# A change to a kernel

A Trainium2 kernel in raw Bass. Each change is traced through the code before it is run; then its result is given, and at the end why.

## The inputs

From the reference program:

~~~python
D_MODEL = 1024
BATCH = 1
SEQ = 512
DEPTH = 1
DEC_BATCH = 8
DEC_SEQ = 4
PAST_LEN = 4096
PAGE_SIZE = 128
W_MIX = 512
N_BRANCH = 4
RG_BLOCKS = 8
RG_BLOCK = W_MIX // RG_BLOCKS
RG_CONV = 4
RG_C = 8.0
CONF_CONV = 31
POOL_WINDOWS = (2, 4, 8, 16)
POOL_GROUPS = len(POOL_WINDOWS)
POOL_GW = W_MIX // POOL_GROUPS
POOL_BUF = max(POOL_WINDOWS) - 1
SC_CONV = 3
D_FF = -(-8 * D_MODEL // (3 * 256)) * 256
IN_COLS = 8 * W_MIX + N_BRANCH * D_MODEL
ALPHA = (2 * DEPTH) ** 0.25
BETA = (8 * DEPTH) ** -0.25
LN_EPS = 1e-5
kernel_name = "hybrid_rglru_conformer_pool_shortconv_decode_step"
~~~

The reference program's inputs, by name, type and shape:

~~~text
x_prompt: float32 [1, 512, 1024]
x_sample: float32 [8, 4, 1024]
state_rglru_h: float32 [1, 8, 512]
state_rglru_conv: float32 [1, 8, 3, 512]
state_conformer_conv: float32 [1, 8, 30, 512]
state_pool: float32 [1, 8, 15, 512]
state_shortconv: float32 [1, 8, 2, 512]
w_in: float32 [1, 1024, 8192]
rg_conv_w: float32 [1, 4, 512]
rg_conv_b: float32 [1, 512]
rg_w_a: float32 [1, 8, 64, 64]
rg_b_a: float32 [1, 512]
rg_w_x: float32 [1, 8, 64, 64]
rg_b_x: float32 [1, 512]
rg_lambda: float32 [1, 512]
cf_conv_w: float32 [1, 31, 512]
cf_conv_b: float32 [1, 512]
cf_ln_g: float32 [1, 512]
cf_ln_b: float32 [1, 512]
pool_w: float32 [1, 4, 128, 128]
pool_scale: float32 [1, 512]
sc_conv_w: float32 [1, 3, 512]
w_branch: float32 [1, 4, 512, 1024]
w_out: float32 [1, 1024, 1024]
ln1_g: float32 [1, 1024]
ln1_b: float32 [1, 1024]
w_ff_gate: float32 [1, 1024, 2816]
w_ff_up: float32 [1, 1024, 2816]
w_ff_down: float32 [1, 2816, 1024]
ln2_g: float32 [1, 1024]
ln2_b: float32 [1, 1024]
~~~

## The kernel

This version passes the check below. Parts that the changes do not touch are left out, as marked.

~~~python
from contextlib import ExitStack
import concourse.bass as bass
from concourse import mybir
F32 = mybir.dt.float32
F32R = mybir.dt.float32r
ALU = mybir.AluOpType
ACT = mybir.ActivationFunctionType
ds = bass.ds
P = 128
D = 1024
W = 512
SEQ = 512
B, T = 8, 4
NT = SEQ + B * T
HALF = NT // 2
FF = 2816
KD, KW, KF = D // P, W // P, FF // P
RING = 4
RG_TAPS, CF_TAPS, SC_TAPS, POOL_BUF = 4, 31, 3, 15
ALPHA = 2.0 ** 0.25
EPS = 1e-5
# ... lines 22 to 28 left out
QUADS = KF - 2
U_DOWN = U_FF + 4
LANDED_Q = U_FF // RING + 1
DOWN_SPLIT = (8, 8, KF - 16)
U_END = U_DOWN + 3 * KD
T_FF = U_OUT // 2
T_DOWN = T_FF + 2
# ... lines 36 to 40 left out
V_CFG, V_CFLB, V_PSC = V_CFB + 1, V_CFB + 2, V_CFB + 3
# ... lines 42 to 46 left out
        self.eng, self.sem, self.base, self.local = eng, sem, 0, 0
        self.start = 0
    def link(self, ins):
        ins.then_inc(self.sem, 1)
        self.local += 1
        return self.base + self.local
    def after(self, value):
        self.eng.wait_ge(self.sem, value)
# ... lines 55 to 64 left out
def build(nc, i_, o_):
    with ExitStack() as ctx:
        def sem(name):
            return ctx.enter_context(nc.semaphore(name))
        CH = NT * 4
# ... lines 70 to 86 left out
        x_hi = new("x_hi", [P, KD, NT], F32R)
        x_lo = new("x_lo", [P, KD, NT], F32R)
        raw = [new(f"raw{s}", [P, 8, P], F32) for s in range(RING)]
        w_hi = [new(f"w_hi{s}", [P, 8, P], F32R) for s in range(RING)]
        w_lo = [new(f"w_lo{s}", [P, 8, P], F32R) for s in range(RING)]
        at_f = take(KD * CH)
        at_s = take(4 * CH)
        ident = new("ident", [P, P], F32)
# ... lines 95 to 103 left out
        bn_mv = new("bn_mv", [P, SEQ // P + 1, 2], F32)
        bn_rs = new("bn_rs", [P, SEQ // P + 1, 2], F32)
# ... lines 106 to 108 left out
        S = [at(f"scr{j}", [P, NT], F32, at_s + j * CH) for j in range(4)]
# ... lines 110 to 130 left out
        Y_D, Y_C, Y_A = y
# ... lines 132 to 143 left out
        h_lo = at("h_lo", [P, KF, NT], F32R, at_r + KF * CH)
# ... lines 145 to 147 left out
        def h_hi(k):
            return h_hi_a[:, k, :] if k < KD else h_hi_b[:, k - KD, :]
        NTILE = SEQ // P
        at_k = at_r + (KF - KD) * CH
        r_tok = at("r_tok", [P, NTILE, D], F32, at_k)
        assert at_k + 4 * NTILE * D <= at_r + KF * CH
        at_t = at_r + 2 * KF * CH
        rs_tok = at("rs_tok", [B * T, D], F32, at_t)
        g_row = at("g_row", [P, D], F32, at_t + 4 * D)
        b_row = at("b_row", [P, D], F32, at_v)
# ... lines 158 to 178 left out
        def landed(q):
            half = q // 2 if isinstance(q, int) else q[0] + q[1] // 2
# ... lines 181 to 189 left out
        ln_tok = at("ln_tok", [32, P], F32, at_i + 4 * D + 16 * W)
        sm_raw = at("sm_raw", [P, 12, P], F32, at_i + 4 * D + 16 * W + 4 * P)
        assert at_i + 4 * D + 16 * W + 4 * P + 48 * P <= at_y + 6 * KW * CH
        PAD_A, PAD_B, PAD_C, PAD_D = RG_TAPS - 1, CF_TAPS - 1, POOL_BUF, SC_TAPS - 1
# ... lines 194 to 199 left out
        def padded(w):
            return w + SEQ + B * (w + T)
# ... lines 202 to 207 left out
        win = [pad("win0", padded(PAD_C)),
               at("win1", [P, padded(PAD_C)], F32, at_st + 4 * 9 * P)]
        assert at_st + 4 * 9 * P + 4 * padded(PAD_C) <= at_u + 5 * CH
        main = ctx.enter_context(nc.psum_tensor("main", [P, 4, 512], F32))
        aux = ctx.enter_context(nc.psum_tensor("aux", [P, 4, 512], F32))
        def slot(s):
# ... lines 214 to 219 stand in the diff
            return ap.rearrange("p (h n) -> p h n", h=2)
        def steps(ap):
            return ap.rearrange("p (b t) -> p b t", b=B)
        def pr(buf, w, first, n=SEQ):
            return buf[:, first:first + n]
        def sa(buf, w, first, n=T, b0=0, b1=B):
            return steps(buf[:, w + SEQ:w + SEQ + B * (w + T)])[:, b0:b1, first:first + n]
# ... lines 227 to 239 left out
        unit_done = sem("unit_done")
        tile_out = [sem("tile_out0"), sem("tile_out1")]
# ... lines 242 to 258 left out
        r_ready, rsq_ready, stat_done = sem("r_ready"), sem("rsq_ready"), sem("stat_done")
# ... lines 260 to 272 left out
            sem(f"p{j}_done") for j in range(1, 8))
        kept_1_ready, kept_2_ready, kept_5_ready = map(sem, ("kept_1_ready", "kept_2_ready", "kept_5_ready"))
        c11_ready, c12_ready, c22_ready = map(sem, ("c11_ready", "c12_ready", "c22_ready"))
        gate_1_ready, gate_2_ready = sem("gate_1_ready"), sem("gate_2_ready")
        hid_1_ready, hid_2_ready = sem("hid_1_ready"), sem("hid_2_ready")
        rows_turned, rows_out = sem("rows_turned"), sem("rows_out")
# ... lines 279 to 285 stand in the diff
        w_out = i_["w_out"].rearrange("a (k p) n -> p (a k) n", p=P)
        w_g = i_["w_ff_gate"].rearrange("a (k p) n -> p (a k) n", p=P)
        w_u = i_["w_ff_up"].rearrange("a (k p) n -> p (a k) n", p=P)
        w_d = i_["w_ff_down"].rearrange("a (k p) n -> p (a k) n", p=P)
        x_p = i_["x_prompt"].rearrange("a (j p) d -> p (a j) d", p=P)
        x_s = i_["x_sample"].rearrange("b t d -> (b t) d")
        o_x = o_["y_prompt"].rearrange("a (j p) d -> p (a j) d", p=P)
        o_s = o_["y_sample"].rearrange("b t d -> (b t) d")
# ... lines 294 to 299 left out
        def _(sp):
            nc.disable_value_cache = True
            def unit(u, s, src):
                if not (isinstance(u, int) and u < RING):
                    sp.wait_ge(w_lo_ready, u - (RING - 1))
                sp.dma_start(raw[s][:, 0:src.shape[1], :], src).then_inc(raw_landed[s], 16)
# ... lines 306 to 333 left out
            for dst, src in small:
                sp.dma_start(dst, src).then_inc(small_landed, 16)
# ... lines 336 to 361 left out
            sp.dma_start(rows2(o_["sample_h"]), h_rows[1:1 + B, :]).then_inc(stored, 16)
# ... lines 363 to 369 left out
            for q in range(2):
                sp.wait_ge(w_lo_ready, U_FF + 2 * q + 2)
                for j, w in enumerate((w_g, w_u)):
                    sp.dma_start(raw[2 * q + j][:, :, :], w[:, :, (q + 2) * P:(q + 3) * P])\
                      .then_inc(raw_landed[2 * q + j], 16)
            with sp.Fori(1, QUADS // 2) as i:
                for p in range(2):
                    sp.wait_ge(right_lo_ready, i * 2 + (p - 1))
                    for j, w in enumerate((w_g, w_u)):
                        sp.dma_start(raw[2 * p + j][:, :, :], w[:, :, ds(i * (2 * P) + (p + 2) * P, P)])\
                          .then_inc(raw_landed[2 * p + j], 16)
            for m in range(KD):
                k = 0
                for part, n in enumerate(DOWN_SPLIT):
                    j = 3 * m + part
                    if j < RING:
                        sp.wait_ge(right_lo_ready, QUADS - 1 + j // 2)
                    if j == 2 * RING:
                        sp.wait_ge(stored, 2 * 16)
                        sp.wait_ge(p4_done, QUADS)
                        for dst, name in ((g_row, "ln2_g"), (b_row, "ln2_b")):
# ... lines 391 to 402 stand in the diff
            sp.wait_ge(tails_stored, 1 + 9 * 16 * KW)
            nc.disable_value_cache = False
        @block.gpsimd
        def _(pool):
            pool.memset(ident[:, :], 0.0).then_inc(consts, 1)
            pool.wait_ge(consts, 1)
            pool.affine_select(out=ident[:, :], in_=ident[:, :], compare_op=ALU.not_equal, fill=1.0,
# ... lines 410 to 417 left out
            pool.memset(bn_mv[:, :, :], 1.0).then_inc(bn_zero, 1)
# ... lines 419 to 423 left out
            def lo(u, s, n):
                pool.wait_ge(w_hi_ready, u + 1)
                pool.tensor_tensor(w_lo[s][:, 0:n, :], raw[s][:, 0:n, :], w_hi[s][:, 0:n, :].bitcast(F32),
# ... lines 427 to 437 left out
            def window_step(c, step):
                if step == 0:
                    pool.wait_ge(tails_taken, c + 1)
                    after(link(pool.tensor_copy(sa(cin_pad, PAD_C, 0, PAD_C), steps(poolT[:, c, :]))))
                    pool.wait_ge(tile_out[1], c * 4 + 4)
                sh, lost = 1 << step, (2 << step) - 1
                src = cin_pad if step == 0 else win[(step - 1) % 2]
# ... lines 445 to 505 left out
            def x1_lo(h, k):
                cols = slice(h * HALF, (h + 1) * HALF)
                pool.wait_ge(x1_hi_ready, h * KD + k + 1)
                pool.tensor_tensor(x_lo[:, k, cols], merged[:, k, cols], x_hi[:, k, cols].bitcast(F32),
# ... lines 510 to 523 left out
                if m < RING - 2:
                    lo(U_FF + m, m, 8)
            for m in range(RING - 2, RING):
                lo(U_FF + m, m, 8)
            for k in range(KD):
                x1_lo(1, k)
            with pool.Fori(0, KD // 4) as i:
# ... lines 531 to 538 stand in the diff
                pool.tensor_tensor(t, t, b_row[:, cols], ALU.add).then_inc(pool_rows, 1)
        @block.scalar
        def _(act):
            def hi(u, s):
                count = (u // RING) * 16 + 16 if isinstance(u, int) else u_quot(u, s)
                if isinstance(u, int) and u >= U_DOWN:
                    count += QUADS // 2 * 16
                act.wait_ge(raw_landed[s], count)
                act.activation(w_hi[s][:, :, :], raw[s][:, :, :], ACT.Copy).then_inc(w_hi_ready, 1)
# ... lines 548 to 550 left out
            act.activation(x_hi[:, :, SEQ:NT], aux[:, 3, 0:256].rearrange("p (k n) -> p k n", k=KD),
                           ACT.Copy).then_inc(x_hi_ready, 1)
            hi(0, 0)
            for k in range(KD):
                act.wait_ge(turned, k + 2)
                bank = (main, aux)[k // 4]
                act.activation(x_hi[:, k, 0:SEQ], bank[:, k % 4, :], ACT.Copy).then_inc(x_hi_ready, 1)
            hi(1, 1)
            for g in range(2):
                act.wait_ge(turned, KD + 3 + g)
                act.activation(confT[:, 2 * g:2 * g + 2, :],
                               aux[:, 1 + g, 0:480].rearrange("p (c n) -> p c n", c=2), ACT.Copy)\
                   .then_inc(conf_ready if g == 0 else tile_out[1], 1)
# ... lines 564 to 569 left out
            act.activation(sm_hi[:, :, :], sm_raw[:, :, :], ACT.Copy).then_inc(sm_hi_ready, 1)
            def in_tile(idx, c):
                kind = IN_ORDER[idx]
                u = c * 8 + idx
                act.wait_ge(unit_done, u + 1)
                ps = slot(idx % 2)
                out_sem = tile_out[idx % 2]
                if kind == B_VAL:
                    act.wait_ge(glu_made, c + 1)
                    act.activation(halves(b_val[:, :]), ps, ACT.Copy).then_inc(out_sem, 1)
                elif kind == B_GATE:
                    act.activation(halves(b_sig[:, :]), ps, ACT.Sigmoid).then_inc(out_sem, 1)
                elif kind == D_C:
                    act.activation(halves(d_c[:, :]), ps, ACT.Copy).then_inc(out_sem, 1)
                elif kind == D_B:
                    act.wait_ge(db_used, c + 1)
                    act.activation(halves(d_b[:, :]), ps, ACT.Copy).then_inc(out_sem, 1)
# ... lines 587 to 596 left out
                elif kind == A_GATE:
                    act.activation(halves(agate[:, c, :]), ps, ACT.Copy).then_inc(out_sem, 1)
                hi(u + RING, idx % RING)
            def pack_tails(c):
                act.wait_ge(cin_used, c + 2)
                act.wait_ge(ax_used, c + 2)
                for (buf, w, n0, n1) in ((glu_pad, PAD_B, 0, 240), (cin_pad, PAD_C, 240, 360),
                                         (ax_pad, PAD_A, 360, 384), (dch_pad, PAD_D, 384, 400)):
                    ins = act.activation(steps(packed[:, n0:n1]), sa(buf, w, T, w), ACT.Copy)
                ins.then_inc(rows_packed, 1)
            def store_tails(c):
# ... lines 608 to 611 left out
                act.activation(st_short[:, :], aux[0:40, 0, 3 * P:4 * P], ACT.Copy).then_inc(tails_out, 1)
                act.wait_ge(tails_out, c + 2)
                cols = ds(c * P, P)
                for dst, r0, r1, src in (
# ... lines 616 to 621 left out
                    act.dma_start(rows3(o_[dst])[r0:r1, cols], src).then_inc(tails_stored, 16)
# ... lines 623 to 633 left out
            def gate(u, s, mm):
                act.wait_ge(unit_done, u + 1)
                act.activation(halves(sig[mm][:, :]), slot(0), ACT.Sigmoid).then_inc(tile_out[0], 1)
                hi(u + RING, s)
            def used(u, s):
                act.wait_ge(unit_done, u + 1)
                hi(u + RING, s)
            def side(j):
                if j < KW:
                    act.wait_ge(side_done, j + 1)
                    act.activation(halves(pool_t[:, j, :]), aslot(j % 2), ACT.Copy,
                                   scale=miscT[:, j, V_PSC:V_PSC + 1]).then_inc(side_out, 1)
                    act.wait_ge(side_out, j + 1)
                    act.activation(Y_C[:, j, :], pool_t[:, j, :], ACT.Copy).then_inc(yc_ready, 1)
                elif j % 2:
                    c = (j - KW) // 2
                    act.wait_ge(side_done, j + 1)
                    for s, dst, b in ((0, th, V_BA), (1, igate, V_BX)):
                        act.activation(halves(dst[:, c, :]), aslot(s), ACT.Sigmoid,
                                       bias=miscT[:, c, b:b + 1]).then_inc(side_out, 1)
            def pairs(q, i, tails=False, jobs=False, deviation=False):
# ... lines 655 to 665 left out
                if deviation:
                    act.wait_ge(bvar_ready, 1)
                    act.activation(b_std[:, :], b_std[:, :], ACT.Sqrt).then_inc(bstd_ready, 1)
                if q == 2:
                    act.wait_ge(bnorm_ready, i + 1)
                    act.activation(S[3][:, :], S[2][:, :], ACT.Sigmoid).then_inc(bsig_ready, 1)
# ... lines 672 to 680 left out
            act.wait_ge(tile_out[1], U_MIX // 2 + 2)
# ... lines 682 to 714 left out
            def affine(h, chunks):
                def part(buf, k):
                    return buf[:, k, h * HALF:(h + 1) * HALF]
                def x1_hi(k):
                    act.wait_ge(affine_ready, h * KD + k + 1)
                    act.activation(part(x_hi, k), part(merged, k), ACT.Copy).then_inc(x1_hi_ready, 1)
                for k in chunks:
                    act.wait_ge(norm_ready, h * KD + k + 1)
                    act.activation(part(merged, k), part(merged, k), ACT.Identity, scale=lnT[:, k:k + 1],
                                   bias=lnT[:, 8 + k:9 + k]).then_inc(affine_ready, 1)
# ... lines 725 to 727 left out
            for m in range(KD):
                if m < RING:
                    act.wait_ge(raw_landed[m], ((U_OUT + RING) // RING) * 16 + 16)
                    act.activation(wx_hi[m][:, :, :], raw[m][:, :, :], ACT.Copy).then_inc(w_hi_ready, 1)
                square(0, m)
            for m in range(KD):
                if m < RING:
                    act.wait_ge(unit_done, U_OUT + m + 1)
# ... lines 736 to 743 left out
            def x_sum_high(j):
                act.wait_ge(x_sum_ready, j + 1)
                act.activation(x_sum_hi[:, j, :, :], x_sum[:, j, :, :], ACT.Copy).then_inc(x_sum_hi_ready, 1)
            def left_high(q, p):
# ... lines 748 to 750 left out
                else:
                    act.wait_ge(unit_done, U_FF + 2 * q + 1)
                act.activation(w_hi[2 * p][:, :, :], raw[2 * p][:, :, :], ACT.Copy).then_inc(left_hi_ready, 1)
            def right_high(q, p):
# ... lines 755 to 757 left out
                else:
                    act.wait_ge(unit_done, U_FF + 2 * q + 2)
                act.activation(w_hi[2 * p + 1][:, :, :], raw[2 * p + 1][:, :, :], ACT.Copy)\
                   .then_inc(right_hi_ready, 1)
            def sum_high(q, p, j):
                act.wait_ge((t1_ready, t2_ready, t4_ready)[j], nth(q, 1))
                act.activation(w_sum_hi[p][j][:, :, :], w_sum[p][j][:, :, :], ACT.Copy).then_inc(t_hi_ready, 1)
            def keep_1(q, p):
# ... lines 766 to 768 left out
                act.activation(kept_1[:, :], main[:, p, 0:HALF], ACT.Copy).then_inc(kept_1_ready, 1)
            def keep_5(q, p):
# ... lines 771 to 773 left out
                act.activation(kept_5[:, :], main[:, 2 + p, 0:HALF], ACT.Copy).then_inc(kept_5_ready, 1)
            def keep_2(q, p):
# ... lines 776 to 778 left out
                act.activation(kept_2[:, :], main[:, p, 0:HALF], ACT.Copy).then_inc(kept_2_ready, 1)
# ... lines 780 to 782 left out
            def silu_2(q, p):
# ... lines 784 to 786 left out
                act.activation(gate_2[:, :], main[:, p, 0:HALF], ACT.Silu).then_inc(gate_2_ready, 1)
            def hid_high(k):
# ... lines 789 to 793 left out
                else:
                    act.wait_ge(tile_out[1], T_FF + k + 2)
                act.activation(h_hi(k), hid[:, k, :], ACT.Copy).then_inc(hid_hi_ready, 1)
# ... lines 797 to 810 left out
            act.wait_ge(unit_done, U_FF + 1)
            act.activation(halves(S[0][:, :]), slot(0), ACT.Silu).then_inc(tile_out[0], 1)
# ... lines 813 to 819 left out
            act.wait_ge(unit_done, U_FF + 3)
            act.activation(halves(S[1][:, :]), aslot(0), ACT.Silu).then_inc(tile_out[0], 1)
# ... lines 822 to 827 left out
            last = QUADS - 1
            for j in range(2):
                act.wait_ge((p2_done, p7_done)[j], last)
# ... lines 831 to 839 left out
            keep_2(last, 1)
# ... lines 841 to 843 left out
            silu_1(last)
# ... lines 845 to 850 left out
            silu_2(last, 1)
            for k in range(KD + 10, KF):
                hid_high(k)
            def rows(m):
                act.wait_ge(rows_turned, m + 1)
                act.activation(r_tok[:, :, m * P:m * P + P],
                               aux[:, m % 2, :].rearrange("p (j n) -> p j n", j=NTILE), ACT.Copy)
                act.activation(rs_tok[:, m * P:m * P + P], aux[0:B * T, 2 + m % 2, 0:P], ACT.Copy)\
                   .then_inc(rows_out, 1)
            for m in range(KD):
                for part in range(3):
                    u = U_DOWN + 3 * m + part
                    if u + RING < U_END:
# ... lines 864 to 885 stand in the diff
                n = len(pairs)
                for k, (wh, wl, xh, xl) in enumerate(pairs):
                    for j, (w, x) in enumerate(((wl, xh), (wh, xl), (wh, xh))):
                        for h in range(2):
                            mm = pe.matmul(ps[:, h, :], w, x[:, h * HALF:(h + 1) * HALF],
                                           start=(k == 0 and j == 0), stop=(last and k == n - 1 and j == 2))
                return mm
            def unit(u, s, xs, ps_slot, first=True, last=True, n0=0, ready=None):
                pe.wait_ge(w_lo_ready, u + 1)
                n = len(xs)
                for k, (xh, xl) in enumerate(xs):
                    if ready:
                        pe.wait_ge(ready, n0 + k + 1)
                    for j, (w, x) in enumerate(((w_lo, xh), (w_hi, xl), (w_hi, xh))):
                        for h in range(2):
                            ps = slot(ps_slot) if isinstance(ps_slot, int) else ps_slot
                            mm = pe.matmul(ps[:, h, :], w[s][:, k, :],
                                           x[:, h * HALF:(h + 1) * HALF],
                                           start=(first and k == 0 and j == 0),
                                           stop=(last and k == n - 1 and j == 2))
                mm.then_inc(unit_done, 1)
# ... lines 907 to 912 left out
            for j in range(SEQ // P):
                pe.wait_ge(x_landed[j], 16)
                for k in range(KD):
                    if j == 0 and k == KD - 1:
                        pe.wait_ge(x_lo_ready, 1)
                    bank = (main, aux)[k // 4]
# ... lines 919 to 923 left out
            def in_tile(idx, c):
                pe.wait_ge(tile_out[idx % 2], c * 4 + (idx // 2 + 1))
# ... lines 926 to 949 left out
            pe.transpose(aux[:, 1, 0:P], ident[:, :], ident[:, :]).then_inc(tails_taken, 1)
# ... lines 951 to 969 left out
            def side(j):
# ... lines 971 to 973 left out
                if j < KW:
                    c, t, src = j, 2 * KW + j, Y_C
                    pe.wait_ge(yc_made, c + 1)
                else:
                    c = (j - KW) // 2
                    t, src = ((j - KW) % 2) * KW + c, Y_A
# ... lines 980 to 992 left out
            def pairs(q, i, xs, branch_ready, tails=False, jobs=False, deviation=False):
                for mm_ in range(2):
                    u = i * 4 + (U_MIX + 16 * q + 2 * mm_)
                    t2_ = i * 2 + ((U_MIX + 16 * q) // 2 + mm_ + 1)
                    pe.wait_ge(tile_out[0], t2_)
# ... lines 998 to 1002 left out
                    pe.wait_ge(tile_out[1], t2_)
# ... lines 1004 to 1025 left out
            def half_unit(hi_w, lo_w, xs, bank, h, ready=None, n0=0, first=True, last=True, k0=0):
                cols = slice(h * HALF, (h + 1) * HALF)
                for k, (xh, xl) in enumerate(xs, k0):
                    if ready:
                        pe.wait_ge(ready, n0 + k + 1)
                    for j, (w, x) in enumerate(((lo_w, xh), (hi_w, xl), (hi_w, xh))):
                        mm = pe.matmul(bank, w[:, k, :], x[:, cols], start=(first and k == k0 and j == 0),
                                       stop=(last and k == k0 + len(xs) - 1 and j == 2))
                return mm
            def sums(h):
# ... lines 1036 to 1040 left out
                pe.wait_ge(r_ready, (h + 1) * KD)
# ... lines 1042 to 1046 left out
            for slot_ in range(2):
                pe.wait_ge(tile_out[slot_], U_OUT // 2 + 1)
            for h in range(2):
                for m in range(KD):
# ... lines 1051 to 1056 left out
                    if step < RING:
                        half_unit(*w, xs[:KD - 1], main[:, step, 0:HALF], 0,
                                  ready=merged_ready if step == 0 else None, last=False)
                        if step == RING - 1:
                            pe.wait_ge(merged_ready, KD)
                            for j in range(RING):
                                half_unit(w_hi[j], w_lo[j], xs[KD - 1:], main[:, j, 0:HALF], 0,
                                          first=False, k0=KD - 1).then_inc(half_done, 1)
                        continue
                    half_unit(*w, xs, main[:, step % 4, 0:HALF], h)\
                        .then_inc((half_done, unit_done)[h], 1)
                    if step == KD:
                        sums(0)
            for h in range(2):
                for j in range(4):
# ... lines 1072 to 1079 left out
                    bank = (main, aux)[j // 2][:, 2 * (j % 2) + h, 0:HALF]
                    mm = half_unit(w_hi[j], w_lo[j], x_in, bank, h,
                                   ready=x1_lo_ready if j == 0 else None, n0=h * KD)
                    if h == 1:
                        mm.then_inc(unit_done, 1)
                    if h == 0 and j == 0:
                        sums(1)
            def block_x(k0, h):
                cols = slice(h * HALF, (h + 1) * HALF)
# ... lines 1089 to 1097 left out
            def last_product(q, p):
                pe.wait_ge(t_lo_ready, nth(q, 3, 3))
                pe.wait_ge(c22_ready, nth(q, 1))
                multiply(main[:, p, 0:HALF], w_sum_hi[p][2], w_sum_lo[p][2], 0, block_x(KH, 1))                    .then_inc(p4_done, 1)
            def quad(q, p, before):
# ... lines 1103 to 1108 left out
                else:
                    pe.wait_ge(tile_out[0], T_FF + 2)
                multiply(bank_a, *left, 0, block_x(0, 0), first=True).then_inc(p1_done, 1)
# ... lines 1112 to 1114 left out
                else:
                    pe.wait_ge(tile_out[1], T_FF + 2)
                    pe.wait_ge(x_sum_lo_ready, 1)
                multiply(bank_c, *sums_[0], 0, sum_x(0), first=True).then_inc(p5_done, 1)
# ... lines 1119 to 1127 left out
                else:
                    pe.wait_ge(tile_out[0], T_FF + 3)
                multiply(bank_b, *left, KH, block_x(KH, 0), first=True).then_inc(p2_done, 1)
# ... lines 1131 to 1143 left out
            def turn_rows(m):
                pe.wait_ge(r_ready, 2 * KD + m + 1)
                if m >= 2:
                    pe.wait_ge(rows_out, m - 1)
                r = S[m % 2]
                for j in range(NTILE):
                    pe.transpose(aux[:, m % 2, j * P:j * P + P], r[:, j * P:j * P + P], ident[:, :])
                pe.transpose(aux[0:B * T, 2 + m % 2, 0:P], r[:, SEQ:NT], ident[:, :]).then_inc(rows_turned, 1)
            pe.wait_ge(tile_out[1], T_DOWN + 1)
            for m in range(KD - 1):
                if m == 1:
                    pe.wait_ge(c12_ready, QUADS)
                elif m == 2:
                    pe.wait_ge(gate_2_ready, QUADS)
                if m >= 2:
                    pe.wait_ge(tile_out[m % 2], T_DOWN + m // 2 + 1)
                k = 0
                for part, n in enumerate(DOWN_SPLIT):
                    u = U_DOWN + 3 * m + part
                    unit(u, u % RING, [(h_hi(k + j), h_lo[:, k + j, :]) for j in range(n)],
                         down_slot(m), first=(part == 0), last=(part == 2), n0=k,
                         ready=hid_lo_ready if m == 0 else None)
                    if m == 0 and part == 0:
                        last_product(QUADS - 1, 1)
# ... lines 1168 to 1203 stand in the diff
            link, after = ch.link, ch.after
            def vec(c, j):
                return miscT[:, c, j:j + 1]
            ve.wait_ge(x_hi_ready, 1)
            ve.tensor_tensor(x_lo[:, :, SEQ:NT], aux[:, 3, 0:256].rearrange("p (k n) -> p k n", k=KD),
                             x_hi[:, :, SEQ:NT].bitcast(F32), ALU.subtract).then_inc(x_lo_ready, 1)
            for k in range(KD):
                ve.wait_ge(x_hi_ready, k + 2)
                bank = (main, aux)[k // 4]
                ve.tensor_tensor(x_lo[:, k, 0:SEQ], bank[:, k % 4, :], x_hi[:, k, 0:SEQ].bitcast(F32),
# ... lines 1214 to 1217 left out
            ve.tensor_copy(lnT[:, :], aux[:, 0, KW * M_ROWS:KW * M_ROWS + 32]).then_inc(tile_out[0], 1)
# ... lines 1219 to 1260 left out
            def every(buf, w, taps):
                first = buf[:, w + SEQ:w + SEQ + B * (w + T)]
# ... lines 1263 to 1275 left out
            def conformer_taps(c, taps, state):
                for t in taps:
                    bank, pin = aux[:, 2 + t % 2, 0:SEQ], pr(glu_pad, PAD_B, t)
# ... lines 1279 to 1289 left out
            for c in range(KW):
                ve.wait_ge(tails_taken, c + 1)
                link(ve.tensor_copy(sa(glu_pad, PAD_B, 0, PAD_B), steps(confT[:, c, :])))
                ve.wait_ge(tile_out[1], c * 4 + 2)
                ve.wait_ge(tile_out[0], c * 4 + 2)
# ... lines 1295 to 1303 left out
                ve.wait_ge(tile_out[0], c * 4 + 3)
                ve.wait_ge(unit_done, c * 8 + 4)
# ... lines 1306 to 1309 left out
                ve.tensor_tensor(sa(dch_pad, PAD_D, PAD_D), steps(dh[:, 1, SEQ - HALF:HALF]),
                                 steps(d_c[:, SEQ:NT]), ALU.mult).then_inc(tile_out[1], 1)
                ve.wait_ge(tile_out[1], c * 4 + 3)
# ... lines 1313 to 1316 left out
                ve.wait_ge(tile_out[0], c * 4 + 4)
# ... lines 1318 to 1323 left out
                ve.wait_ge(tile_out[0], c * 4 + 5)
# ... lines 1325 to 1341 left out
            def product(q, i, mm):
                u = i * 4 + (U_MIX + 16 * q + 2 * mm)
                ve.wait_ge(tile_out[0], i * 2 + ((U_MIX + 16 * q) // 2 + mm + 2))
                ve.wait_ge(unit_done, u + 2)
                m = i * 2 + mm
                if q == 0:
                    ve.tensor_tensor(halves(merged[:, m, :]), slot(1), halves(sig[mm][:, :]), ALU.mult)\
                      .then_inc(tile_out[1], 1)
                    return
                ve.tensor_tensor(halves(prod[:, :]), slot(1), halves(sig[mm][:, :]), ALU.mult)\
                  .then_inc(tile_out[1], 1)
# ... lines 1353 to 1438 left out
            def residual_half(h, m):
                step, cols = h * KD + m, slice(h * HALF, (h + 1) * HALF)
# ... lines 1441 to 1447 left out
                if 1 <= m < KD - 1:
# ... lines 1449 to 1451 left out
                    ins = ve.tensor_tensor(acc_r[:, :], before, merged[:, m, cols], ALU.add)
# ... lines 1453 to 1467 left out
            def normalise(h, chunks):
                def part(k):
# ... lines 1470 to 1492 left out
            def ff_product(f, up_slot):
                ve.wait_ge(tile_out[0], T_FF + f + 2)
                ve.wait_ge(unit_done, U_FF + 2 * f + 2)
                ve.tensor_tensor(halves(hid[:, f, :]), up_slot, halves(S[f][:, :]), ALU.mult)\
                  .then_inc(tile_out[1], 1)
# ... lines 1498 to 1538 left out
            def add_12(q, p):
                ve.wait_ge(p3_done, nth(q, 1))
                ve.wait_ge(kept_2_ready, nth(q, 1))
                ve.tensor_tensor(up_1[:, :], main[:, 2 + p, 0:HALF], kept_2[:, :], ALU.add).then_inc(c12_ready, 1)
            def add_22(q, p):
# ... lines 1544 to 1547 left out
                ve.tensor_tensor(up_2[:, :], main[:, p, 0:HALF], kept_5[:, :], ALU.add).then_inc(c22_ready, 1)
# ... lines 1549 to 1611 left out
            last = QUADS - 1
# ... lines 1613 to 1616 left out
            hidden_2(last - 1)
            for k in range(2, 6):
                hid_low(k)
            add_11(last, 1)
            hid_low(6)
            add_12(last, 1)
            hid_low(7)
            add_22(last, 1)
            hidden_1(last)
            for k in range(KD, KD + 10):
                hid_low(k)
            hidden_2(last)
            for k in range(KD + 10, KF):
                hid_low(k)
            def row_statistics(m):
                ve.wait_ge(rows_out, m + 1)
                for j in range(NTILE):
                    link(ve.bn_stats(bn[:, j, m, :], r_tok[:, j, m * P:m * P + P]))
                link(ve.bn_stats(bn[0:B * T, NTILE, m, :], rs_tok[:, m * P:m * P + P]))
            for m in range(KD - 1):
                if m >= 2:
                    ve.wait_ge(rows_turned, m - 1)
# ... lines 1639 to 1650 stand in the diff
                for j in range(j0, j1):
                    q = P if j < NTILE else B * T
                    t = r_tok[:, j, D - P:D] if j < NTILE else rs_tok[:, D - P:D]
                    link(ve.bn_stats(bn[0:q, j, KD - 1, :], t))
                after(ch.base + ch.local)
                for j in range(j0, j1):
                    q = P if j < NTILE else B * T
                    ins = ve.bn_aggr(bn_mv[0:q, j, :], bn[0:q, j, :, :].rearrange("p k s -> p (k s)"))
                    if j < j1 - 1:
                        link(ins)
                ins.then_inc(bn_var, 1)
                ve.wait_ge(bn_std, h + 1)
                after(link(ve.reciprocal(bn_rs[:, j0:j1, 0:1], bn_rs[:, j0:j1, 0:1])))
                ve.scalar_tensor_tensor(bn_rs[:, j0:j1, 1:2], bn_mv[:, j0:j1, 0:1], -1.0,
# ... lines 1665 to 1688 stand in the diff
_INS = ["x_prompt", "x_sample", "state_rglru_h", "state_rglru_conv", "state_conformer_conv", "state_pool",
        "state_shortconv", "w_in", "rg_conv_w", "rg_conv_b", "rg_w_a", "rg_b_a", "rg_w_x", "rg_b_x",
        "rg_lambda", "cf_conv_w", "cf_conv_b", "cf_ln_g", "cf_ln_b", "pool_w", "pool_scale", "sc_conv_w",
        "w_branch", "w_out", "ln1_g", "ln1_b", "w_ff_gate", "w_ff_up", "w_ff_down", "ln2_g", "ln2_b"]
_OUTS = [("y_prompt", (1, SEQ, D)), ("y_sample", (B, T, D)),
         ("prompt_h", (1, 1, W)), ("prompt_rgc", (1, 1, 3, W)), ("prompt_cf", (1, 1, 30, W)),
         ("prompt_pool", (1, 1, 15, W)), ("prompt_sc", (1, 1, 2, W)),
         ("sample_h", (1, B, W)), ("sample_rgc", (1, B, 3, W)), ("sample_cf", (1, B, 30, W)),
         ("sample_pool", (1, B, 15, W)), ("sample_sc", (1, B, 2, W))]
def kernel(**inputs):
# ... lines 1699 to 1702 left out
    arrays, ins, outs = {}, {}, {}
    for name in _INS:
        a = _np.ascontiguousarray(inputs[name])
        arrays[f"in_{name}"] = a
        ins[name] = nc.dram_tensor(f"in_{name}", a.shape, mybir.dt.from_np(a.dtype), kind="ExternalInput").ap()
    for name, shape in _OUTS:
        outs[name] = nc.dram_tensor(f"out_{name}", shape, F32, kind="ExternalOutput").ap()
    build(nc, ins, outs)
    r = _run(nc, [arrays], core_ids=[0])
    return tuple(r.results[0][f"out_{name}"] for name, _ in _OUTS)
~~~

## The check

Each version is built for the chip and then run in the instruction-level simulator with its race detector on. The run must end, and the outputs must be finite and agree with the reference within bounds. A version can fail by a data race, a semaphore race, a deadlock, NaN or inf, wrong values, a read of memory that it has not written, or a refusal by the build. The simulator fills memory that was never written with NaN and refuses most reads of bytes that still belong to an earlier tile.

## Change 1, to the kernel above

~~~diff
--- before.py
+++ after.py
@@ -214,6 +214,9 @@
             return main[:, 2 * s:2 * s + 2, 0:HALF]
         def aslot(s):
             return aux[:, 2 * s:2 * s + 2, 0:HALF]
+        g_ps = main[:, 0:2, :].rearrange("p a n -> p (a n)")
+        b_ps = aux[:, 2:4, :].rearrange("p a n -> p (a n)")
+        LAST = ((3, 3 * P, NT), (0, 0, P), (1, P, 2 * P), (2, 2 * P, 3 * P))
         def down_slot(m):
             return aslot(1) if m == 0 else slot(m % 2)
         def halves(ap):
@@ -279,7 +282,7 @@
         row_vecs, bn_zero = sem("row_vecs"), sem("bn_zero")
         bn_var, bn_std, bn_scale = sem("bn_var"), sem("bn_std"), sem("bn_scale")
         row_normed, rows_ready, pool_rows = sem("row_normed"), sem("rows_ready"), sem("pool_rows")
-        last_half, last_out = sem("last_half"), sem("last_out")
+        last_done, last_out, vecs_copied = sem("last_done"), sem("last_out"), sem("vecs_copied")
         stored = sem("stored")
         w_in = i_["w_in"].rearrange("a (k p) n -> p (a k) n", p=P)
         w_br = i_["w_branch"].rearrange("a b (k p) n -> p (a b k) n", p=P)
@@ -391,12 +394,12 @@
                             sp.dma_start(dst[:, :], i_[name].to_broadcast([P, D])).then_inc(row_vecs, 16)
                     unit(U_DOWN + j, j % RING, w_d[:, k:k + n, m * P:m * P + P])
                     k += n
-            for n, (rdy, cnt, dst, src) in enumerate((
-                    (rows_ready, 1, o_x[:, 0, :], r_tok[:, 0, :]), (pool_rows, 2, o_x[:, 1, :], r_tok[:, 1, :]),
-                    (rows_ready, 2, o_x[:, 2, :], r_tok[:, 2, :]),
-                    (pool_rows, 4, o_x[:, 3, D // 2:D], r_tok[:, 3, D // 2:D]),
-                    (rows_ready, 3, o_s, rs_tok[:, :]),
-                    (rows_ready, 4, o_x[:, 3, 0:D // 2], r_tok[:, 3, 0:D // 2]))):
+            for rdy, cnt, dst, src in (
+                    (rows_ready, 1, o_s, rs_tok[:, :]), (pool_rows, 2, o_x[:, 3, :], r_tok[:, 3, :]),
+                    (rows_ready, 2, o_x[:, 0, :], r_tok[:, 0, :]),
+                    (rows_ready, 3, o_x[:, 2, 0:D // 2], r_tok[:, 2, 0:D // 2]),
+                    (rows_ready, 4, o_x[:, 2, D // 2:D], r_tok[:, 2, D // 2:D]),
+                    (pool_rows, 4, o_x[:, 1, :], r_tok[:, 1, :])):
                 sp.wait_ge(rdy, cnt)
                 sp.dma_start(dst, src).then_inc(stored, 16)
             sp.wait_ge(stored, 16 * 8)
@@ -531,8 +534,8 @@
                 for j in range(12):
                     lo(i * 12 + (U_DOWN + j), j % RING, DOWN_SPLIT[j % 3])
             pool.wait_ge(row_vecs, 32)
-            for n, (j, cols) in enumerate(((1, slice(0, D)), (3, slice(D // 2, D)))):
-                t = r_tok[:, j, cols]
+            for n, j in enumerate((3, 1)):
+                t, cols = r_tok[:, j, :], slice(0, D)
                 pool.wait_ge(row_normed, n + 1)
                 pool.tensor_tensor(t, t, g_row[:, cols], ALU.mult).then_inc(pool_rows, 1)
                 pool.wait_ge(pool_rows, 2 * n + 1)
@@ -864,22 +867,23 @@
                         used(u, u % RING)
                 if m >= 1:
                     rows(m - 1)
-            act.wait_ge(rows_turned, KD)
-            act.activation(r_tok[:, 0:2, D - P:D], aux[:, 1, 0:2 * P].rearrange("p (j n) -> p j n", j=2),
-                           ACT.Copy).then_inc(rows_out, 1)
-            for h, (j0, j1, j, cols) in enumerate(((0, 2, 1, slice(0, D)), (2, 5, 3, slice(D // 2, D)))):
-                if h == 1:
-                    act.wait_ge(rows_turned, KD + 1)
-                    act.activation(r_tok[:, 2:4, D - P:D],
-                                   aux[:, 1, 2 * P:4 * P].rearrange("p (j n) -> p j n", j=2), ACT.Copy)
-                    act.activation(rs_tok[:, D - P:D], aux[0:B * T, 3, 0:P], ACT.Copy).then_inc(rows_out, 1)
-                act.wait_ge(bn_var, h + 1)
-                act.activation(bn_rs[:, j0:j1, 0:1], bn_mv[:, j0:j1, 1:2], ACT.Sqrt, bias=EPS)\
-                   .then_inc(bn_std, 1)
-                act.wait_ge(bn_scale, h + 1)
-                t = r_tok[:, j, cols]
-                act.activation(t, t, ACT.Identity, scale=bn_rs[:, j, 0:1], bias=bn_rs[:, j, 1:2])\
-                   .then_inc(row_normed, 1)
+            act.wait_ge(row_vecs, 32)
+            act.wait_ge(tile_out[0], T_DOWN + KD // 2 + 1)
+            act.activation(g_ps, g_row[:, :], ACT.Copy).then_inc(vecs_copied, 1)
+            act.activation(b_ps, b_row[:, :], ACT.Copy).then_inc(vecs_copied, 1)
+            for n, (j, c0, c1) in enumerate(LAST):
+                act.wait_ge(rows_turned, KD + n)
+                ins = act.activation(r_tok[:, j, D - P:D], aux[:, 1 - n % 2, 0:P], ACT.Copy)
+                if n == 0:
+                    ins = act.activation(rs_tok[:, D - P:D], aux[0:B * T, 1, P:2 * P], ACT.Copy)
+                ins.then_inc(rows_out, 1)
+                act.wait_ge(bn_var, n + 1)
+                j1 = j + 2 if n == 0 else j + 1
+                act.activation(bn_rs[:, j:j1, 0:1], bn_mv[:, j:j1, 1:2], ACT.Sqrt, bias=EPS).then_inc(bn_std, 1)
+                if n in (0, 2):
+                    act.wait_ge(bn_scale, n + 1)
+                    act.activation(r_tok[:, j, :], r_tok[:, j, :], ACT.Identity, scale=bn_rs[:, j, 0:1],
+                                   bias=bn_rs[:, j, 1:2]).then_inc(row_normed, 1)
         @block.tensor
         def _(pe):
             def passes(ps, pairs, last):
@@ -1168,36 +1172,38 @@
                     k += n
                 if m >= 1:
                     turn_rows(m - 1)
+            def turn_last(n):
+                j, c0, c1 = LAST[n]
+                pe.wait_ge(r_ready, 3 * KD + n)
+                pe.wait_ge(rows_out, KD - 2 + n)
+                mm = pe.transpose(aux[:, 1 - n % 2, 0:P], S[1][:, c0:c0 + P], ident[:, :])
+                if c1 - c0 > P:
+                    mm = pe.transpose(aux[0:B * T, 1, P:2 * P], S[1][:, c0 + P:c1], ident[:, :])
+                mm.then_inc(rows_turned, 1)
             pe.wait_ge(tile_out[1], T_DOWN + (KD - 1) // 2 + 1)
-            for h in range(2):
+            for n, (j, c0, c1) in enumerate(LAST):
+                bank = main[:, 2 + n % 2, 0:c1 - c0]
+                if n >= 2:
+                    pe.wait_ge(r_ready, 3 * KD + n - 2)
                 k = 0
-                for part, n in enumerate(DOWN_SPLIT):
+                for part, parts_ in enumerate(DOWN_SPLIT):
                     u = U_END - 3 + part
-                    if h == 0:
+                    if n == 0:
                         pe.wait_ge(w_lo_ready, u + 1)
-                    mm = half_unit(w_hi[u % RING], w_lo[u % RING],
-                                   [(h_hi(k + j), h_lo[:, k + j, :]) for j in range(n)],
-                                   main[:, 2 + h, 0:HALF], h, first=(part == 0), last=(part == 2))
-                    k += n
-                    if h == 1:
-                        mm.then_inc(unit_done, 1)
-                    elif part == 2:
-                        mm.then_inc(last_half, 1)
+                    w_h, w_l = w_hi[u % RING], w_lo[u % RING]
+                    for i in range(parts_):
+                        xh, xl = h_hi(k + i)[:, c0:c1], h_lo[:, k + i, c0:c1]
+                        for t, (w, x) in enumerate(((w_l, xh), (w_h, xl), (w_h, xh))):
+                            mm = pe.matmul(bank, w[:, i, :], x, start=(k + i == 0 and t == 0),
+                                           stop=(k + i == KF - 1 and t == 2))
+                    k += parts_
                     if part == 0:
-                        if h == 0:
+                        if n == 0:
                             turn_rows(KD - 2)
                         else:
-                            pe.wait_ge(r_ready, 3 * KD)
-                            pe.wait_ge(rows_out, KD - 2)
-                            for j in range(2):
-                                mm = pe.transpose(aux[:, 1, j * P:j * P + P], S[1][:, j * P:j * P + P],
-                                                  ident[:, :])
-                            mm.then_inc(rows_turned, 1)
-            pe.wait_ge(r_ready, 3 * KD + 1)
-            pe.wait_ge(rows_out, KD)
-            for j in range(2, NTILE):
-                pe.transpose(aux[:, 1, j * P:j * P + P], S[1][:, j * P:j * P + P], ident[:, :])
-            pe.transpose(aux[0:B * T, 3, 0:P], S[1][:, SEQ:NT], ident[:, :]).then_inc(rows_turned, 1)
+                            turn_last(n - 1)
+                mm.then_inc(last_done, 1)
+            turn_last(len(LAST) - 1)
         @block.vector
         def _(ve):
             ch = Chain(ve, dve)
@@ -1639,12 +1645,14 @@
                 residual(m, U_DOWN + 3 * m + 3, T_DOWN + m // 2 + 2, 2 * KD, S[m % 2][:, :])
                 if m >= 1:
                     row_statistics(m - 1)
-            def residual_last(h):
-                cols = slice(h * HALF, (h + 1) * HALF)
-                ve.scalar_tensor_tensor(S[2][:, cols], x_lo[:, KD - 1, cols].bitcast(F32), ALPHA,
-                                        main[:, 2 + h, 0:HALF], ALU.mult, ALU.add).then_inc(last_out, 1)
-                ve.wait_ge(last_out, h + 1)
-                ve.scalar_tensor_tensor(S[1][:, cols], x_hi[:, KD - 1, cols].bitcast(F32), ALPHA, S[2][:, cols],
+            def residual_last(n):
+                j, c0, c1 = LAST[n]
+                bank = main[:, 2 + n % 2, 0:c1 - c0]
+                ve.wait_ge(last_done, n + 1)
+                ve.scalar_tensor_tensor(bank, x_lo[:, KD - 1, c0:c1].bitcast(F32), ALPHA, bank,
+                                        ALU.mult, ALU.add).then_inc(last_out, 1)
+                ve.wait_ge(last_out, n + 1)
+                ve.scalar_tensor_tensor(S[1][:, c0:c1], x_hi[:, KD - 1, c0:c1].bitcast(F32), ALPHA, bank,
                                         ALU.mult, ALU.add).then_inc(r_ready, 1)
             def last_statistics(h, j0, j1):
                 ve.wait_ge(rows_out, KD + h)
@@ -1665,24 +1673,27 @@
                                         bn_rs[:, j0:j1, 0:1], ALU.mult, ALU.mult).then_inc(bn_scale, 1)
                 ve.wait_ge(bn_scale, h + 1)
             def finish(t, q, j, cols):
-                after(link(ve.scalar_tensor_tensor(t, t, bn_mv[0:q, j, 0:1], g_row[0:q, cols],
+                after(link(ve.scalar_tensor_tensor(t, t, bn_mv[0:q, j, 0:1], g_ps[0:q, cols],
                                                    ALU.subtract, ALU.mult)))
-                ve.scalar_tensor_tensor(t, t, bn_rs[0:q, j, 0:1], b_row[0:q, cols], ALU.mult, ALU.add)\
+                ve.scalar_tensor_tensor(t, t, bn_rs[0:q, j, 0:1], b_ps[0:q, cols], ALU.mult, ALU.add)\
                   .then_inc(rows_ready, 1)
             ve.wait_ge(rows_turned, KD - 2)
-            ve.wait_ge(last_half, 1)
             residual_last(0)
             row_statistics(KD - 2)
             ve.wait_ge(bn_zero, 1)
-            last_statistics(0, 0, 2)
-            ve.wait_ge(row_vecs, 32)
+            last_statistics(0, 3, NTILE + 1)
+            residual_last(1)
+            ve.wait_ge(vecs_copied, 2)
+            finish(rs_tok[:, :], B * T, NTILE, slice(0, D))
+            last_statistics(1, 0, 1)
+            residual_last(2)
             finish(r_tok[:, 0, :], P, 0, slice(0, D))
-            ve.wait_ge(unit_done, U_END)
-            residual_last(1)
-            last_statistics(1, 2, NTILE + 1)
-            finish(r_tok[:, 2, :], P, 2, slice(0, D))
-            finish(rs_tok[:, :], B * T, NTILE, slice(0, D))
-            finish(r_tok[:, 3, 0:D // 2], P, 3, slice(0, D // 2))
+            last_statistics(2, 1, 2)
+            residual_last(3)
+            last_statistics(3, 2, 3)
+            for half in range(2):
+                cols = slice(half * D // 2, (half + 1) * D // 2)
+                finish(r_tok[:, 2, cols], P, 2, cols)
 N_SMALL = 21
 PER_REC = 14
 PER_B = 4
~~~

### Trace

1. The diff, hunk by hunk.
   - Adds `g_ps` (main banks 0-1), `b_ps` (aux banks 2-3) and `LAST`, four column pieces (3, 384-544), (0, 0-128), (1, 128-256), (2, 256-384).
   - Semaphores: `last_half` goes; `last_done` and `vecs_copied` come.
   - SP: six output stores reordered over `rows_ready` and `pool_rows`.
   - Pool: rows j=3 then j=1, full width.
   - Scalar: copies the two vectors to PSUM, then four turns of copy, Sqrt and (for n = 0, 2) Identity.
   - Tensor: four column pieces on main banks 2, 3, 2, 3; `turn_last(n)` writes aux banks 1, 0, 1, 0.
   - Vector: `residual_last(n)` works in place in PSUM; `finish` reads `g_ps` and `b_ps`; new call order.

2. Can the Scalar copy into `g_ps` meet a live accumulator? `down_slot(m)` puts m = 2, 4, 6 on main 0-1. The PE waits `T_DOWN + m // 2 + 1` on `tile_out[m % 2]`: T_DOWN+4 for m=6. `residual(6, ...)` carries T_DOWN+3+2 = T_DOWN+5. Scalar waits `T_DOWN + KD // 2 + 1` = T_DOWN+5, so bank 0-1 use by m=6 has been released. The residual body is left out, but its count sequence is the one the PE itself uses for reusing the slot. The last chunk uses only main 2-3. Closed.

3. Can `b_ps` meet the small transposes? `turn_rows(6)` writes aux[0:32, 2] and `turn_rows(5)` writes aux[0:32, 3]. Scalar runs `rows(6)` first, which waits `rows_turned` 7, so both transposes are complete and both reads stand earlier in Scalar's strict FIFO, with the `g_ps` copy between. `turn_last(0)` puts its sample piece at aux[0:32, 1, 128:256], off bank 3. The m=0 accumulator, `aslot(1)`, was consumed before row 0 could be turned. No PE write reaches aux 2-3 afterwards.

4. Is the copy legal? It is fp32 into PSUM from Scalar, 1024 elements over two adjacent banks. The Trainium skill's page "PSUM — Partial Sum Buffer" requires 4-byte writes from this engine and limits a matmul to one bank; its bank limit is not stated for Scalar. "ScalarE: Activation LUTs" gives a PSUM free limit of 4K, above 1024. The source is ready: `row_vecs` 32 needs both DMAs, issued at j == 8 of the down loads, well before the tail.

5. PE accumulation. n=0: width 160 in main bank 2, start at k=0, t=0, stop at k=21, t=2. `DOWN_SPLIT` is 8, 8, 6, so k runs 0-7, 8-15, 16-21. The start covers the whole piece, and each bank holds one group at a time. n=1 takes bank 3. Before either, `tile_out[1]` reaches T_DOWN+4, the release of m=5. n=2 reuses bank 2 after `r_ready` 24, which is `residual_last(0)`; n=3 reuses bank 3 after 25, `residual_last(1)`. Weights of the last three units stay in slots: nothing beyond U_END is loaded, so reading them four times is sound. Removing the last `unit_done` increments matters only to waits above U_DOWN+21: `used` runs up to u = U_DOWN+19 and `residual(6)` waits U_DOWN+21. The old `unit_done, U_END` wait is removed with it.

6. Is the in-place residual ordered? The first instruction reads x_lo (SBUF) and `bank` (PSUM), writes `bank`, increments `last_out`; the second waits `last_out` n+1. Each has one PSUM tensor input, and the output is fp32. While Vector is in bank 2 for n=0, the PE is in bank 3; n=2 does not start before `r_ready` 24. For n=2 Vector waits `last_done` 3, and the PE is then in bank 3. No bank is shared by two engines at once.

7. S[1] reuse: `turn_rows(5)` reads it last; Vector waits `rows_turned` KD-2 = 6 before the first piece. Later pieces use disjoint columns, so `turn_last(0)` reading 384-544 can overlap the write of 0-128.

8. Transpose targets. `turn_last(n)` waits `r_ready` 24+n and `rows_out` 6+n. n=0, aux bank 1: `rows(5)` made `rows_out` 6. n=1, bank 0: `rows(6)` made 7. n=2, bank 1: Scalar's n=0 turn made 8, on the second copy, behind the first. n=3, bank 0: 9. `rows_turned` goes 8, 9, 10, 11, matching Scalar's `KD + n`. Scalar reads aux 1-n%2, the same bank, and the rs part from columns 128-256.

9. Does the four-way handshake deadlock?
   - PE n=0, part 0, then `turn_rows(6)` needs `r_ready` 23 from `residual(6)`. Then `last_done` 1 lets Vector make `r_ready` 24.
   - PE n=1, part 0, `turn_last(0)` needs 24 and goes. Scalar makes `rows_out` 8; `last_statistics(0, 3, 5)` makes `bn_var` 1; Scalar makes `bn_std` 1; Vector makes `bn_scale` 1.
   - `residual_last(1)` needs `last_done` 2, which needs nothing further. It makes 25.
   - PE n=2 does `turn_last(1)` on 25; statistics 1 get `rows_out` 9; Scalar n=1 has no `bn_scale` wait. `residual_last(2)` makes 26.
   - PE n=3 does `turn_last(2)`; statistics 2 get 10; `residual_last(3)` takes `last_done` 4 and makes 27; `turn_last(3)` then gives `rows_out` 11 for statistics 3.
   
   Every wait is met by an earlier step.

10. Statistics pieces. `last_statistics(0, 3, 5)` handles j=3 and j=4; Scalar's `j1 = j + 2` covers both and `bn_mv` is preset by Pool (`bn_zero`). `row_statistics(6)` precedes it, so all eight chunks exist. For one-row calls the single `bn_aggr` carries `bn_var`. Scalar's r_tok copy is followed by its Identity on the same row only after `rows_out`, `bn_var` and `bn_scale` have gone round through Vector, so that same-engine read-after-write is fenced.

11. `finish` reads. Vector waits `vecs_copied` 2 before its first use. Scalar makes those counts before turn 0, so the wait cannot block. `g_ps[0:q]` is one PSUM input beside SBUF t and a pointer scalar. The copies write banks nobody else writes, and no other engine reads those banks with Vector.

12. Pool and stores. `row_normed` 1 is Scalar n=0, row 3; 2 is n=2, row 1: Pool's (3, 1). `rows_ready` 1 is rs_tok, 2 row 0, 3 and 4 the halves of row 2 (0-512, 512-1024). SP's list pairs exactly: `o_s` 1, row 3 at `pool_rows` 2, row 0 at 2, halves at 3 and 4, row 1 at `pool_rows` 4. Six stores plus two earlier make the 8 of `stored, 16 * 8`. All four prompt rows and the sample rows are covered once.

13. Weighing. No fault was found. The riskiest new access is the write of `b_ps` over aux banks 2-3 just after the small transposes, closed by `rows(6)` with its wait on `rows_turned` 7; next is the reuse of main bank 2 by piece 2, closed by `pe.wait_ge(r_ready, 3 * KD + n - 2)`. A small doubt remains over the two-bank Scalar write and the left-out residual body. The forecast is a pass.

Verdict before the run: it passes the check (chance of passing: 89 in 100).

### Result

The version failed with a data race.

~~~text
RaceCondition: Single-core race (core 0)
WRITE(aux) without proper synchronization with prior op READ(aux) which is Activation instruction #607, but this WRITE is only synchronized with Activation instructions through #601.
Prior Instruction I-2213 : ACT Activation out=[dt.float32@rs_tok_125_set+768:[[1024, 32], [1, 128]]] in=[dt.float32@aux_set+1024:[[2048, 32], [1, 128]], 0, 1, 0] func=ActivationFunctionType.Copy  update:S[rows_out]++1
Current Instruction I-2217 : ACT Activation out=[dt.float32@aux_set+1024:[[2048, 128], [1, 1024]]] in=[dt.float32@b_row_127_set:[[1024, 128], [1, 1024]], 0, 1, 0] func=ActivationFunctionType.Copy  update:S[vecs_copied]++1
~~~

## Trying a fix

The current instruction, I-2217, is Scalar's new copy of `b_row` into `b_ps`, all of aux banks 2-3. The prior one, I-2213 (Activation #607), copies aux bank 2 into columns 768-895 of `rs_tok`: the second copy of `rows(6)`, whose increment makes `rows_out` 7. The write is synchronized with Activation only through #601. Step 3 of the trace trusted Scalar's program order, but issue order is not completion. `rows_turned` 7 proves the transposes finished, and the `tile_out[0]` wait proves Vector's release; neither proves Scalar's own last read. `rows(5)` reads bank 3 in the same way. The repair must make `b_ps` wait for both reads. A wait on `rows_out` for KD - 1 = 7 does so, placed after the `g_ps` copy, which touches main only.

~~~diff
--- before.py
+++ after.py
@@ -871,4 +871,5 @@
             act.wait_ge(tile_out[0], T_DOWN + KD // 2 + 1)
             act.activation(g_ps, g_row[:, :], ACT.Copy).then_inc(vecs_copied, 1)
+            act.wait_ge(rows_out, KD - 1)
             act.activation(b_ps, b_row[:, :], ACT.Copy).then_inc(vecs_copied, 1)
             for n, (j, c0, c1) in enumerate(LAST):
~~~

The seven calls `rows(0)` to `rows(6)` each raise `rows_out` once, all earlier on Scalar, so the count 7 arrives without help from anything behind the wait: no deadlock is added. It covers the reads of bank 2 and of bank 3. No count changes and no space is taken. The remaining risk is a later race in the four-piece tail that this first stop hid; its printed waits recount correctly, so a pass is likely. Chance of passing: 88 in 100.

The patched version passed the check.

The run confirms that the wait on `rows_out` ends the reported race and that no further fault stopped the check; the patched version was not run on a chip. The patch cures the fault by ordering the `b_ps` copy after the earlier reads. It keeps the whole change and gives up only Scalar's freedom to begin that copy before the last read has completed.

## Why change 1 failed

The rule comes from the message: an earlier Scalar read counts as finished only when a wait or an explicit drain shows it. Before the change, PE was the engine that reused these banks in the printed tail, and its waits on `rows_out` in `turn_rows` and before the last transposes guarded that reuse.

On a chip harm is unlikely. The Trainium skill's "PSUM — Partial Sum Buffer" calls the Scalar queue strict FIFO, and "ScalarE: Activation LUTs" measures about 93 ns of overlap between neighbours. The 1024-element `g_ps` copy between the two lasts about 1 µs by that page's timing. The wait thus mainly supplies the proof the checker asks for.

The trace in hindsight. Step 3 met the exact pair and closed it with "both reads stand earlier in Scalar's strict FIFO, with the `g_ps` copy between". The order named there is real, but the closing does not hold under this check. Step 13 fails too: it closed the same access, which it ranked riskiest, by the wait on `rows_turned` 7, and that wait covers the transposes but not Scalar's own reads in `rows(5)` and `rows(6)`.

The printed code showed the need. The reads end in `.then_inc(rows_out, 1)`, and no printed wait on `rows_out` stands on Scalar before `b_ps`. The removed PE code had `pe.wait_ge(rows_out, KD)` before it wrote aux bank 3 again, and `turn_rows` has `pe.wait_ge(rows_out, m - 1)`. The change gave the reuse to Scalar without carrying such a wait along.

The counts in steps 2, 5, 8, 9 and 12 recount correctly. The doubt about a two-bank Scalar write did not come true: the patched version keeps it.

To carry over. When a change makes an engine write bytes that the same engine read earlier, look for an explicit drain or a wait that shows the read complete: on a semaphore which that read or a later compute instruction of that engine increments, or on a count that another engine raises after such a wait. A semaphore raised by the producer before the read, and the queue's FIFO order, do not satisfy this checker.
